# A change to a kernel

A Trainium2 kernel in raw Bass. Each change is traced through the code before it is run; then its result is given, and at the end why.

## The inputs

From the reference program:

~~~python
D_MODEL = 1024
BATCH = 1
SEQ = 1024
DEPTH = 1
DEC_BATCH = 8
DEC_SEQ = 1
PAST_LEN = 2048
PAGE_SIZE = 128
NSA_HEADS = 8
NSA_KV_HEADS = 2
NSA_HPG = NSA_HEADS // NSA_KV_HEADS
HEAD_DIM = 64
CMP_LEN = 32
CMP_STRIDE = 16
CMP_RATIO = CMP_LEN // CMP_STRIDE
CMP_HIDDEN = 256
SEL_BLOCK = 64
SEL_TOPK = 16
WINDOW = 512
Q_BLOCK = 128
SEL_BIG = 1e9
HG_HEADS = 4
HG_DK = 128
HG_DV = 128
HG_CHUNK = 64
REL_BUCKETS = 32
REL_MAX_DIST = 4096
D_FF = ((8 * D_MODEL // 3 + 127) // 128) * 128
CONV_W = 3
DN_ALPHA = (2.0 * DEPTH) ** 0.25
DN_BETA = (8.0 * DEPTH) ** -0.25
LN_EPS = 1e-5
NSA_QW = NSA_HEADS * HEAD_DIM
NSA_KVW = NSA_KV_HEADS * HEAD_DIM
HG_KW = HG_HEADS * HG_DK
HG_VW = HG_HEADS * HG_DV
IN_SIZES = (NSA_QW,) + (NSA_KVW,) * 6 + (3 * NSA_HEADS, HG_KW, HG_KW, HG_VW, HG_VW, 2 * D_MODEL)
D_IN = sum(IN_SIZES)
kernel_name = "nsa_hgrn2_parallel_deepnorm_adaln_step"
~~~

The reference program's inputs, by name, type and shape:

~~~text
x_prompt: float32 [1, 1024, 1024]
x_sample: float32 [8, 1, 1024]
cache_cmp_k: float32 [1, 160, 128, 2, 64]
cache_cmp_v: float32 [1, 160, 128, 2, 64]
cache_sel_k: float32 [1, 160, 128, 2, 64]
cache_sel_v: float32 [1, 160, 128, 2, 64]
cache_win_k: float32 [1, 8, 512, 2, 64]
cache_win_v: float32 [1, 8, 512, 2, 64]
state_hgrn: float32 [1, 8, 4, 128, 128]
state_ffn_conv: float32 [1, 8, 2, 2816]
page_table: int32 [8, 16]
c_prompt: float32 [1, 1024]
c_sample: float32 [8, 1024]
rel_table: float32 [32, 8]
hg_lower_bounds: float32 [2, 512]
w_ada: float32 [1, 1024, 6144]
b_ada: float32 [1, 6144]
w_in: float32 [1, 1024, 5400]
cmp_w1: float32 [1, 2, 2048, 256]
cmp_b1: float32 [1, 2, 256]
cmp_w2: float32 [1, 2, 256, 64]
cmp_b2: float32 [1, 2, 64]
cmp_pe: float32 [1, 2, 32, 64]
w_nsa_o: float32 [1, 512, 1024]
hg_norm_w: float32 [1, 128]
w_hg_o: float32 [1, 512, 1024]
w_out: float32 [1, 1024, 1024]
ln1_g: float32 [1, 1024]
ln1_b: float32 [1, 1024]
w_up: float32 [1, 1024, 2816]
w_gate: float32 [1, 1024, 2816]
conv_w: float32 [1, 3, 2816]
conv_b: float32 [1, 2816]
w_down: float32 [1, 2816, 1024]
ln2_g: float32 [1, 1024]
ln2_b: float32 [1, 1024]
~~~

## The kernel

This version passes the check below. Parts that the changes do not touch are left out, as marked.

~~~python
from contextlib import ExitStack
from collections import namedtuple
import math
import numpy as np
import concourse.bass as bass
from concourse import mybir
ALU = mybir.AluOpType
ACT = mybir.ActivationFunctionType
AX = mybir.AxisListType
F32 = mybir.dt.float32
F32R = mybir.dt.float32r
I32 = mybir.dt.int32
U32 = mybir.dt.uint32
P = 128
D = 1024
KD = D // P
L = 1024
NT = L // P
NB = 8
T = L + NB
# ... lines 21 to 34 left out
FF = 2816
FT = FF // P
# ... lines 37 to 88 left out
def build(nc, a, o):
# ... lines 90 to 92 left out
    def sem(name):
        if name in stores:
            return stores[name]
        held.append(nc.alloc_semaphore(name))
        return held[-1]
# ... lines 98 to 105 left out
    with ExitStack() as ctx:
        PS = ctx.enter_context(nc.psum_tensor("PS", [P, 8, 512], F32))
        m = {}
        m["ident"] = sb(ctx, "ident", [P, P])
# ... lines 110 to 116 left out
        m["x1"] = nc.dram_tensor("x1_rows", [T, D], F32)
# ... lines 118 to 120 left out
        with ExitStack() as left:
# ... lines 122 to 204 left out
            with hg:
# ... lines 206 to 218 left out
                m["E"], m["X"] = at("decays", [P, 3, L], 18592), at("X", [P, 3, L], 30880)
# ... lines 220 to 223 left out
                m["mix"] = at("mix", [P, KD, T], 33024)
                m["G1"] = at("merge_gate_1", [P, KD, T], 0)
# ... lines 226 to 232 left out
        m["h2l"] = sb(ctx, "part_lo_2", [P, KD, T], side="right")
        m["h2h"] = sb(ctx, "part_hi_2", [P, KD, T], side="right")
        def low(name, shape, offset, dt=F32):
            return nc.alloc_sbuf_tensor_at(name, shape, dt, offset=low0 + offset)
        m["ff_raw"] = low("w_raw", [P, 2, KD, 2 * P], 98976)
        m["ff_zu"], m["ff_zg"] = low("w_plain_up", [P, 2, 2, KD, P], 115360), low("w_plain_gate", [P, 2, 2, KD, P], 66048)
        for name, shape, offset in (("cw", [P, 4 * FT], low_at), ("decb", [P, FT, NB], low_at + 352), ("upl", [P, 2, FT], low_at + 1056)):
# ... lines 240 to 247 left out
    def __init__(self, eng, sem, n=0):
        self.eng, self.sem, self.n = eng, sem, n
# ... lines 250 to 259 left out
def modulation_and_norm(nc, a, o, m, PS, sem):
    ident, adaT, hTh, hTl, epsc, cT, bT, gsum = (m[x] for x in ("ident", "adaT", "hTh", "hTl", "epsc", "cT", "bT", "gsum"))
    w_dram = a["w_ada"][0].rearrange("(k p) n -> p k n", p=P)
    consts_in, c_in, x_in = sem("m_consts_in"), sem("m_c_in"), [sem("m_x_in0"), sem("m_x_in1")]
# ... lines 264 to 279 left out
    with ExitStack() as st:
# ... lines 281 to 284 left out
        hT = sb("hT", [P, KD, T])
# ... lines 286 to 294 left out
        def part(t, p):
            k, half = pieces[p]
            return t[:, :, L:T] if p == DECODE else t[:, k, 512 * half:512 * half + 512]
# ... lines 298 to 309 left out
        def _(sp):
# ... lines 311 to 320 left out
            sp.dma_start(x[:, 0:4, :], xs[:, 0:4, :]).then_inc(x_in[0], 16)
            block_in(0)
            block_in(1)
            sp.dma_start(x[:, 4:NT, :], xs[:, 4:NT, :]).then_inc(x_in[1], 16)
            sp.dma_start(x[0:NB, NT, :], a["x_sample"][:, 0, :]).then_inc(x_in[1], 16)
# ... lines 326 to 441 left out
        def _(v):
# ... lines 443 to 448 left out
            def normalized(x_part, mine):
                v.wait_ge(x_in[x_part], 16 * (x_part + 1))
# ... lines 451 to 468 left out
            def mods(pair):
                v.wait_ge(rowT_done, 2 * pair + 2)
                for q, t0 in enumerate((4 * pair, KD + 4 * pair)):
# ... lines 472 to 488 left out
            for n, p in enumerate(hi_dve):
# ... lines 490 to 514 left out
class SplitWeights:
    def __init__(self, nc, st, sem, name, width, placed=None):
        if placed is None:
            self.raw = st.enter_context(nc.sbuf_tensor(name + "_raw", [P, 2, 4, width], F32))
# ... lines 519 to 534 left out
    def low(self, pool, u, landed, cols=256):
        for s in range(2):
            pool.wait_ge(self.hi_done, 2 * u + s + 1)
            pool.wait_ge(self.raw_in[s], landed)
            k = slice(4 * s, 4 * s + 4)
            pool.tensor_tensor(r32(self.lo[:, u % 2, k, 0:cols]), self.raw[:, s, :, 0:cols], self.hi[:, u % 2, k, 0:cols],
                               ALU.subtract).then_inc(self.lo_done, 1)
    def ready(self, pe, u):
        pe.wait_ge(self.lo_done, 2 * u + 2)
def product(pe, out, left, right, tiles):
    for k in range(tiles):
        (lh, ll), (rh, rl) = left(k), right(k)
        for i, (x, y) in enumerate(((lh, rh), (lh, rl), (ll, rh))):
            last = pe.matmul(out, r32(x), r32(y), start=k + i == 0, stop=k == tiles - 1 and i == 2)
    return last
def products(pe, PS, events, weights, mm_done, even_read, odd_read, h_in=()):
    unit = -1
    for e, (u, left, right, rows, cols) in enumerate(events):
# ... lines 553 to 560 left out
W3 = T // 3
# ... lines 562 to 565 left out
def project_attention(nc, a, o, m, PS, sem):
    kv, qT, ksT, kwT, bg, ident = (m[x] for x in ("kv", "qT", "ksT", "kwT", "bg", "ident"))
    w_dram = a["w_in"][0].rearrange("(k p) n -> p k n", p=P)
    mm_done, spilled, weights = m["pa_mm"], sem("pa_spilled"), m["w_att"]
# ... lines 570 to 574 left out
    with ExitStack() as st:
# ... lines 576 to 578 left out
        for u, (z0, cols) in enumerate(units[:3]):
# ... lines 580 to 595 left out
        def _(sp):
            sp.dma_start(m["h_hi_dram"][:, :, :], m["hTh"][:, :, :]).then_inc(spilled, 16)
            sp.dma_start(m["h_lo_dram"][:, :, :], m["hTl"][:, :, :]).then_inc(spilled, 16)
            for u, (z0, cols) in enumerate(units):
# ... lines 600 to 626 left out
            for i, name in enumerate(("cmp_k", "cmp_v", "sel_k", "sel_v")):
# ... lines 628 to 632 left out
            for i, name in enumerate(("win_k", "win_v")):
# ... lines 634 to 716 left out
        def _(v):
# ... lines 718 to 728 left out
            for n, (dstT, c0, cols) in enumerate(((ksT, 0, 512), (ksT, 512, 512), (kwT, 0, 512), (kwT, 512, 512), (ksT, L, NB), (kwT, L, NB))):
                v.wait_ge(kT_done, n + 1)
                v.tensor_copy(dstT[:, c0:c0 + cols], PS[:, n, 0:cols]).then_inc(kT_read, 1)
def compress_and_decode(nc, a, o, m, PS, sem):
    ident, kcT, vc, kcTp, vcp, Qz, Qd, qT, rowsI, kv, ksT, kwT, bg, cp, da = (m[x] for x in (
        "ident", "kcT", "vc", "kcTp", "vcp", "Qz", "Qd", "qT", "rows", "kv", "ksT", "kwT", "bg", "cp", "da"))
# ... lines 735 to 766 left out
    with ExitStack() as st:
# ... lines 768 to 775 left out
        (blkmap, same, seqof, seqofT, headof, earlier, S, Z, SW, imp_ok, x3, mn, sm, coef, gd, PcT, imp, I, rank, smask, xn) = (da[x] for x in (
            "blkmap", "samegroup", "seqof", "seqof_t", "headof", "earlier", "S_sel", "first_scores", "S_win", "is_normal", "x3", "mins_dec",
            "sums_dec", "coef_dec", "gates_dec", "PcT", "imp", "imp_group", "rank_gt", "smask", "xn_dec"))
# ... lines 779 to 796 left out
        def _(sp):
            wa_dram = a["w_ada"][0].rearrange("(k p) n -> p k n", p=P)
            for n, ch in enumerate(LATE):
# ... lines 800 to 873 left out
        def _(pe):
# ... lines 875 to 933 left out
            def first_scores():
# ... lines 935 to 945 left out
                pe.matmul(PS[0:R, 3, 128:136], Qd[:, :], ksT[:, L:T], start=True, stop=True)
                pe.matmul(PS[0:R, 3, 136:144], Qd[:, :], kwT[:, L:T], start=True, stop=True)
# ... lines 948 to 995 left out
        def read_chunks(eng, odd, done):
            for k, (u, i, n, base) in enumerate(items):
# ... lines 998 to 1019 left out
        def read_keys(eng, odd, done):
            for k, (_, _, n, base) in enumerate(sel):
# ... lines 1022 to 1062 left out
        def _(v):
            own = Count(v, dve)
            for g in range(KV):
                r = slice(HD * g, HD * g + HD)
                q = qT[r, :, L:T].rearrange("p j b -> p b j")
# ... lines 1068 to 1188 left out
def decode_attention(nc, a, o, m, PS, sem):
    ident, kv, vc, Qz, rowsI, oT, da, cp = (m[x] for x in ("ident", "kv", "vc", "Qz", "rows", "oT", "da", "cp"))
# ... lines 1191 to 1212 left out
    (KwT, vw, seqof, S, Z, SW, x3, mn, sm, coef, gd, smask, PT, PTw, PcgT, XnT, xn, oR) = (da[x] for x in (
         "KwT", "vw_raw", "seqof", "S_sel", "first_scores", "S_win", "x3", "mins_dec", "sums_dec", "coef_dec", "gates_dec", "smask",
         "PT_dec", "PTw_dec", "PcgT", "XnT", "xn_dec", "o_rows_dec"))
# ... lines 1216 to 1233 left out
    def tensor(pe):
# ... lines 1235 to 1265 left out
        for i, (c0, cols) in enumerate(rev_pieces):
# ... lines 1267 to 1305 left out
    def scalar(act):
# ... lines 1307 to 1321 left out
        for n, (c0, cols) in enumerate(rev_pieces):
            act.wait_ge(rev_mm, n + 1)
            act.activation(revS[:, c0:c0 + cols], PS[0:HEADS, rev_bank[n % 2], 0:cols], ACT.Copy).then_inc(rev_read, 1)
    def vector(v):
# ... lines 1326 to 1365 left out
        for g in range(KV):
            r = slice(HD * g, HD * g + HD)
            src = PS[r, 7, 0:2 * P].rearrange("p (b h) -> p b h", h=32)[:, :, HPG * g:HPG * g + HPG]
            v.tensor_copy(oT[r, :, L:T], src.rearrange("p b j -> p j b")).then_inc(o_done, 1)
    return Programs(sync, gpsimd, tensor, scalar, vector)
def prompt_attention(nc, a, o, m, PS, sem):
    ident, kv, ksT, kwT, bg, kcTp, vcp, qT, oT = (m[x] for x in ("ident", "kv", "ksT", "kwT", "bg", "kcTp", "vcp", "qT", "oT"))
    assert L // SELB <= TOPK
# ... lines 1374 to 1382 left out
    for n, (j, i) in enumerate(steps):
# ... lines 1384 to 1399 left out
    with ExitStack() as st:
# ... lines 1401 to 1408 left out
        S_, W_, C_ = 0, L, L + WIN + P
        SW = L + WIN + 2 * P
        S = sb("scores", [P, 2, KV, SW])
# ... lines 1412 to 1456 left out
        def _(pe):
# ... lines 1458 to 1487 left out
            def transposes(n, g):
# ... lines 1489 to 1491 left out
                for G in of[n, g]:
                    bank_free(G)
                    for k, (kind, key) in enumerate(groups[G][1]):
# ... lines 1495 to 1508 left out
            def values(n):
# ... lines 1510 to 1516 left out
                for k, (kind, key) in enumerate(mine):
# ... lines 1518 to 1656 left out
def project_hgrn(nc, a, o, m, PS, sem, at, keep):
    iv, ohT, qh, kk, lf, fd, qd, kd, ident = (m[x] for x in ("iv", "ohT", "qh", "kk", "lf", "fd", "qd", "kd", "ident"))
# ... lines 1659 to 1662 left out
    mm_done, even_read, odd_read, lb_in, lb_mm, lb_ready, lb_exp, dve, sig_done, f_ready, ln_done = (sem("ph_" + x) for x in (
        "mm_done", "even_read", "odd_read", "lb_in", "lb_mm", "lb_ready", "lb_exp", "dve", "sig_done", "f_ready", "ln_done"))
    with ExitStack() as st:
# ... lines 1666 to 1676 left out
        for u, (out, h) in enumerate(heads):
# ... lines 1678 to 1772 left out
        def _(pool):
# ... lines 1774 to 1780 left out
            for J in range(3):
                pool.wait_ge(exp_done, J + 1)
                parts_over(pool)
                pool.tensor_tensor(pair_halves(X[:, J], J)[0], pair_halves(E[:, J], J)[0], pair_halves(kk[:, 0, 0:L], J)[0], ALU.mult)\
                    .then_inc(mul_done, 1)
        @block.vector
        def _(v):
            own = Count(v, dve)
            def first_difference(J):
                b0, b1 = pair_halves(lf[:, 0, 0:L], J)
# ... lines 1791 to 1809 left out
            for e in range(1, NEV, 2):
# ... lines 1811 to 1813 left out
                if e == ends[5] - 1:
# ... lines 1815 to 1819 left out
                    own(v.tensor_copy(fd[:, :, :], lf[:, :, L:T]))
                    own.wait()
                    v.tensor_copy(kd[:, :, :], kk[:, :, L:T]).then_inc(f_ready, 1)
                if e == ends[6] - 1:
                    v.wait_ge(even_read, ends[5] // 2)
                    v.wait_ge(odd_read, ends[5] // 2)
                    v.tensor_copy(qd[:, :, :], qh[:, :, L:T])
                h = (e - ends[6] - 3) // 2
                if 0 <= h < HH:
# ... lines 1829 to 1832 left out
                    if h == HH - 1:
                        v.wait_ge(scan_done, NT * HH)
                        v.tensor_scalar(nref[:, :, :], lf[:, :, 0:L].rearrange("p h (c n) -> p h c n", n=P)[:, :, :, P // 2 - 1], -1.0, None, ALU.mult)\
# ... lines 1836 to 1842 left out
                if e > ends[LAST - 1] + 3 and e % 2:
                    J = (e - ends[LAST - 1] - 4) // 2
                    v.wait_ge(exp_done, J + 1)
                    v.tensor_tensor(pair_halves(X[:, J], J)[1], pair_halves(E[:, J], J)[1], pair_halves(qh[:, 0, 0:L], J)[1], ALU.mult)\
# ... lines 1847 to 1854 left out
        last = act.activation(E[:, slot, q:q + 64], lf[:, h, q:q + 64], ACT.Exp, bias=nref[:, h, c:c + 1])
    return last
def hgrn_and_merge(nc, a, o, m, PS, sem, at):
    ident, iv, ss, qh, kk, lf, fd, qd, kd, eend, S, epsc, ohT = (m[x] for x in (
        "ident", "iv", "ss", "qh", "kk", "lf", "fd", "qd", "kd", "eend", "state", "epsc", "ohT"))
# ... lines 1860 to 1873 left out
    o_hi, o_low, mm_done, first, second, mixed = (sem("mx_" + x) for x in ("o_hi", "o_low", "mm_done", "first", "second", "mixed"))
# ... lines 1875 to 1878 left out
    with ExitStack() as st:
        E, X = m["E"], m["X"]
        Qb = at("Qb", [P, 2, L], 43168)
# ... lines 1882 to 1974 left out
        def _(pool):
            for x in range(2):
                pool.memset(att[:, x, :, :], 0.0).then_inc(att_zero, 1)
            for J in range(AHEAD, jobs):
# ... lines 1979 to 1982 left out
                q, k = qh[:, h, 0:L], kk[:, h, 0:L]
# ... lines 1984 to 2010 left out
        def _(pe):
# ... lines 2012 to 2130 left out
            for e, (u, j, n, b) in enumerate(events):
# ... lines 2132 to 2146 left out
        def _(act):
            b_end = lf[:, :, 0:L].rearrange("p h (c n) -> p h c n", n=P)[:, :, :, P - 1]
# ... lines 2149 to 2155 left out
            def exponential(J):
# ... lines 2157 to 2167 left out
                elif w == 7:
                    products_done(act, J - 3)
                    act.activation(E[:, J % 3, :], lf[:, h, 0:L], ACT.Exp).then_inc(exp_done, 1)
# ... lines 2171 to 2200 left out
            for e, (u, j, n) in enumerate(gates):
# ... lines 2202 to 2237 left out
        def _(v):
            own = Count(v, dve)
            def diff(J):
                h, w = divmod(J, 9)
                products_done(v, J - 3)
                b0, b1 = pair_halves(lf[:, h, 0:L], w)
# ... lines 2244 to 2248 left out
            def multiply(J):
# ... lines 2250 to 2255 left out
                keys = kk[:, h, 0:L]
                k_then_q = bass.AP(keys.tensor, keys.offset, [list(keys.ap[0]), [2 * half, NT << w], [half - T, 2], [1, half]])
# ... lines 2258 to 2337 left out
            d = ohT[:, :, L:T]
# ... lines 2339 to 2347 left out
            for e, (u, j, n, b) in enumerate(events):
# ... lines 2349 to 2356 left out
def plain_group(pe, PS, place, w, hh, hl, half):
    c0 = T // 2 * half
    for k in range(KD):
        for i, (wt, ht) in enumerate(((w[:, 0], hh), (w[:, 0], hl), (w[:, 1], hh))):
            for c in range(2):
                last = pe.matmul(PS[:, 2 * place + c, 0:T // 4], r32(wt[:, k, :]), r32(ht[:, k, c0 + T // 4 * c:c0 + T // 4 * c + T // 4]),
                                 start=k + i == 0, stop=k == KD - 1 and i == 2)
    return last
def output_projection(nc, a, o, m, PS, sem, low):
    ident, adaT, mix, epsc, x1, h2h, h2l, w_high, w_low = (m[x] for x in ("ident", "adaT", "mix", "epsc", "x1", "h2h", "h2l", "w_high", "w_low"))
    raw, zu, zg, cw, decb = (m[x] for x in ("ff_raw", "ff_zu", "ff_zg", "ff_cw", "ff_decb"))
    ff = m["ff_sems"]
    x_in, x1_out = ([sem(f"op_{x}{i}") for i in range(3)] for x in ("x_in", "x1_out"))
# ... lines 2370 to 2379 left out
    DQ = D // 4
    LO, HI = slice(0, 512), slice(512, D)
    with ExitStack() as st:
# ... lines 2383 to 2386 left out
        gr = low("gate_rows", [NB + 1, D], 61696)
# ... lines 2388 to 2398 left out
        decb2 = low("dec_tap", [P, FT, NB], 142176)
        old, cwR = low("conv_state_rows", [2 * NB, FF], 45312), low("conv_rows", [4 * FT, P], 141408)
# ... lines 2401 to 2409 left out
        def modulated(s):
            if s == DEC:
                hi, lo = (x[:, :, :].rearrange("p k (a n) -> p k a n", a=2)[:, :, :, L // 2:T // 2] for x in (h2h, h2l))
# ... lines 2413 to 2415 left out
        def _(sp):
            def load(s):
# ... lines 2418 to 2422 left out
                sp.dma_start(y[0:rows[s], s % 3, :], src).then_inc(x_in[s % 3], 16)
            def store(s):
# ... lines 2425 to 2428 left out
                sp.dma_start(x1[P * t:P * t + rows[s], :], y[0:rows[s], s % 3, :]).then_inc(x1_out[s % 3], 16)
            sp.dma_start(one[:, :], a["c_prompt_row"][:, :]).then_inc(one_in, 16)
            sp.dma_start(old[:, :], a["state_ffn_conv"][0].rearrange("b j f -> (b j) f")).then_inc(k_in, 16)
            sp.dma_start(cwR[0:3 * FT, :], a["conv_w"][0].rearrange("j (f p) -> (j f) p", p=P)).then_inc(k_in, 16)
            sp.dma_start(cwR[3 * FT:4 * FT, :], a["conv_b"][0].rearrange("(f p) -> f p", p=P)).then_inc(k_in, 16)
# ... lines 2434 to 2452 left out
        def _(pe):
# ... lines 2454 to 2459 left out
            def quarter_rows(s, quarter):
                half = quarter // 2
                for k in range(4 * (quarter % 2), 4 * (quarter % 2) + 4):
                    if half == 0 and k % 4 == 0:
                        pe.wait_ge(mix_lo, s + 1 if s else k // 4 + 1)
                    for i, (x_, w_) in enumerate(passes(s, k, slice(512 * half, 512 * half + 512))):
                        last = pe.matmul(PS[:, pair(s) + half, :], r32(x_), r32(w_), start=k + i == 0, stop=k == KD - 1 and i == 2)
                return last
            def gate_row():
                pe.wait_ge(one_in, 16)
                pe.wait_ge(gr_read, 1)
                for half in range(2):
                    last = pe.matmul(PS[:, 6 + half, :], one[:, :], gr[:, 512 * half:512 * half + 512], start=True, stop=True)
                last.then_inc(gb_mm, 1)
            def constants(part):
                if part == 0:
                    pe.wait_ge(k_in, 16 * 3)
                    pe.transpose(PS[:, 4, 0:4 * FT], cwR[:, :], ident[0:4 * FT, 0:4 * FT])
                for f in range(FT // 2 * part, FT // 2 * part + FT // 2):
# ... lines 2479 to 2481 left out
            def decode_rows(s):
                pe.wait_ge(xd_ready, 1)
                for k in range(KD):
                    for i, w_ in enumerate((w_high, w_low)):
                        for q in range(4):
                            last = pe.matmul(PS[32 * q:32 * q + NB, pair(s), 0:DQ], xd[:, k, :], w_[k][:, DQ * q:DQ * q + DQ],
                                             start=k + i == 0, stop=k == KD - 1 and i == 1)
                return last
            def transpose(s):
                r = rows[s]
                pe.wait_ge(norm2_done, s + 1)
                if s >= 2:
                    pe.wait_ge(h2_done, s - 1)
                    if s - 2 == LASTS:
                        pe.wait_ge(h2_half, 1)
                for k in range(KD):
                    out = PS[:, 4 + pair(s) + k // 4, P * (k % 4):P * (k % 4) + r] if s != DEC else PS[:, 4 + pair(s), NB * k:NB * k + NB]
                    last = pe.transpose(out, z[0:r, P * k:P * k + P], ident[0:r, 0:r])
                last.then_inc(tr_done, 1)
# ... lines 2501 to 2619 left out
        def _(v):
# ... lines 2621 to 2624 left out
            v.tensor_copy(xd[:, :, :], mix[:, :, L:T]).then_inc(xd_ready, 1)
# ... lines 2626 to 2628 left out
            v.tensor_copy(gr[:, :], PS[0:NB + 1, 4:6, :].rearrange("p a n -> p (a n)")).then_inc(gr_read, 1)
# ... lines 2630 to 2653 left out
            def residual_norm(s):
# ... lines 2655 to 2658 left out
                v.wait_ge(x_in[s % 3], 16 * (s // 3 + 1))
                if s == DEC:
                    for q in range(1, 4):
                        v.tensor_copy(tm[:, DQ * q:DQ * q + DQ], PS[32 * q:32 * q + NB, pair(s), 0:DQ]).then_inc(dec_moved, 1)
                    v.wait_ge(dec_moved, 3)
                v.tensor_tensor(tm, tm, gr[0:NB, :] if s == DEC else gB[:, :], ALU.mult).then_inc(gated, 1)
# ... lines 2665 to 2679 left out
            for s in range(LASTS):
# ... lines 2681 to 2683 left out
                if s == 0:
                    v.wait_ge(k_mm, 1)
                    v.tensor_copy(cw[:, :], PS[:, 4, 0:4 * FT]).then_inc(k_read, 1)
                    v.wait_ge(k_read, 1)
                    old_ps = PS[:, 5, 0:16 * FT].rearrange("p (f b j) -> p f b j", f=FT, b=NB)
                    taps = [cw[:, FT * j:FT * j + FT, None].to_broadcast([P, FT, NB]) for j in range(4)]
# ... lines 2690 to 2716 left out
GROUPS = 8 * PLAIN
UNITS = FT - 2 * PLAIN
HALF, QUART, TOK = T // 2, T // 4, L // 2
LAST_SUM = GROUPS + 7 * UNITS
ACT_BLOCKS, DOWN_BLOCKS = 7, FT // 2
def ffn(nc, a, o, m, PS, sem, low):
    ident, adaT, epsc, x1, h2h, h2l = (m[x] for x in ("ident", "adaT", "epsc", "x1", "h2h", "h2l"))
    raw, zu, zg, cw, decb, upl = (m["ff_" + x] for x in ("raw", "zu", "zg", "cw", "decb", "upl"))
    raw_in, mm_done, z_hi, z_lo = (m["ff_sems"][x] for x in ("raw_in", "mm_done", "z_hi", "z_lo"))
    NP = FT // 2
    X, Y, Z = (PS[:, 2 * s:2 * s + 2, 0:QUART] for s in range(3))
    SETS = (X, Y, Z, PS[:, 6:8, 0:QUART])
    CONV, DEC_BANK = 6, 7
# ... lines 2730 to 2732 left out
    DQ = D // 4
    P1, P6, P5, P7, P2, P4, P3 = range(7)
    D1, D2, D6, D5, D7, D3, D4 = range(7)
    with ExitStack() as st:
# ... lines 2737 to 2739 left out
        ring = low("w_ring", [P, 5, 2, 4, P], 66048)
        sw = low("w_sums", [P, 3, 4, P], 86528)
        su = low("out_sums", [P, 3, HALF], 92672)
        as0, as1 = low("act_sums_first", [P, 4, TOK], 86528), low("act_sums", [P, 4, TOK], 115360)
        wdT = low("w_down_sums", [P, 4, 512], 123552)
# ... lines 2745 to 2752 stand in the diff
        drow, misc, rows3 = low("dec_row", [P, D], 127648), low("dec_y", [P, D], 131744), low("gate_row_dec", [P, D], 135840)
        st6 = low("stats3", [P, 2, 2, 6], 141440)
        mv, sd, nb = low("mv3", [P, 2, 2], 141536), low("sd3", [P, 2], 141568), low("minus_mean", [P, 2], 141600)
        one = low("prompt_row_f", [NB + 1, P], 142016)
        act_dram = nc.dram_tensor("act_blocks", [ACT_BLOCKS, P, NP, TOK], F32)
        sum_dram = nc.dram_tensor("w_down_blocks", [4, P, NP, 512], F32)
        (drained, conv0, conv_done, gelu_done, cv_done, actd_done, as_done, kept, t_done, t_hi, t_lo, w_s, w_hi, w_lo,
         s1_read, y_read, z_read, x_read, halo, upd_done, wd_in, wd_sums, wd_kept, dec_done, dve) = (
            sem("fu_" + x) for x in (
                "drained", "conv0", "conv_done", "gelu_done", "cv_done", "actd_done", "as_done", "kept", "t_done", "t_hi", "t_lo", "w_s",
                "w_hi", "w_lo", "s1_read", "y_read", "z_read", "x_read", "halo", "upd_done", "wd_in", "wd_sums", "wd_kept", "dec_done", "dve"))
        (p_hi, a_lo, b_lo, down_done, copied, added, one_in, x_in, xd_in, g2_in, b2_in, tr_new, new_read, tr_last, last_read, gr_mm, gr_read,
         gb_mm, gb_read, dec_read, gated, dec_res, res_done, g2_copied, stat_done, std_done, rec_done, norm_done, pool_own, scaled,
         high_scaled, high_shifted) = (
            sem("fd_" + x) for x in (
                "p_hi", "a_lo", "b_lo", "down_done", "copied", "added", "one_in", "x_in", "xd_in", "g2_in", "b2_in", "tr_new", "new_read",
# ... lines 2769 to 2779 stand in the diff
        def up_all(i, h):
            return two(up[:, i, h, 2:HALF + 2])
        def cv_all(i, h):
            return two(cv[:, i, h, :])
# ... lines 2784 to 2827 left out
        def _(sp):
# ... lines 2829 to 2837 left out
            def keep(p):
                sp.wait_ge(cv_done, 4 * p + 4)
# ... lines 2840 to 2843 left out
            def load_down(j):
                if j:
                    sp.wait_ge(wd_sums, 4 * j)
                    sp.wait_ge(dec_done, 2 * j)
# ... lines 2848 to 2850 left out
            def keep_down(j):
                sp.wait_ge(wd_sums, 4 * j + 4)
                sp.dma_start(sum_dram[:, :, j, :].rearrange("i p n -> p i n"), wdT[:, :, :]).then_inc(wd_kept, 16)
            def down_operands(w):
                p, j = divmod(w, NP)
                if w >= 4:
                    sp.wait_ge(p_hi, w - 3)
                    sp.wait_ge(b_lo, w - 3)
                    if w - 4 >= 6:
                        sp.wait_ge(a_lo, w - 9)
                else:
                    sp.wait_ge(w_lo, q_of(FT - 1, P4) + 1)
                if p < 2 or p == D4:
                    sp.wait_ge(kept, 48 * (j + 1))
                else:
                    sp.wait_ge(kept, 48 * NP)
                sp.dma_start(draw[w % 4][:, 0, :], act_dram[p, :, j, :]).then_inc(p_in[w % 4], 16)
                if p in (D1, D2, D3):
                    f, c = {D1: (0, 0), D2: (1, 0), D3: (1, 1)}[p]
                    src = down_dram[:, 2 * j + f, 512 * c:512 * c + 512]
                else:
                    if p == D6:
                        sp.wait_ge(wd_kept, 16 * NP)
                    src = sum_dram[{D6: 0, D5: 1, D7: 2, D4: 3}[p], :, j, :]
                sp.dma_start(draw[w % 4][:, 1, :], src).then_inc(p_in[w % 4], 16)
            sp.dma_start(one[:, :], a["c_prompt_row"][:, :]).then_inc(one_in, 16)
            load(3)
            sp.dma_start(o["ffn_conv_s"][0, :, 0, :], a["state_ffn_conv"][0, :, 1, :]).then_inc(new_stored, 16)
# ... lines 2879 to 2885 left out
            keep_down(0)
# ... lines 2887 to 2889 left out
            keep_down(1)
            load(8)
            load(9)
            keep_down(2)
            for p in range(4, NP):
# ... lines 2895 to 2899 left out
                if p < NP - 1:
                    keep_down(p - 1)
            for w in range(4):
                down_operands(w)
            keep_down(NP - 2)
            load_down(NP - 1)
# ... lines 2906 to 2933 stand in the diff
                    sp.wait_ge(high_shifted, 1)
                if n >= 2:
                    sp.wait_ge(stored[n % 2], 16 * (n // 2))
                if t < NT:
                    sp.dma_start(o["y_p"][0, P * t:P * t + P, :], xr[:, t, :]).then_inc(stored[n % 2], 16)
# ... lines 2939 to 2946 stand in the diff
        def _(pe):
            def plain(p, gate, i, h, place):
                w = (zu, zg)[gate][:, i]
                pe.wait_ge(z_lo, 4 * p + 2 * gate + i + 1)
# ... lines 2951 to 2955 left out
            pe.wait_ge(cv_done, 1)
            plain(0, 1, 0, 1, 2)
            pe.wait_ge(cv_done, 2)
# ... lines 2959 to 2963 left out
            pe.wait_ge(cv_done, 3)
            plain(1, 0, 0, 1, 2)
            pe.wait_ge(cv_done, 4)
# ... lines 2967 to 2975 left out
            def dec(j):
                pe.wait_ge(wd_in, 16 * (j + 1))
                pe.wait_ge(actd_done, j + 1)
                for i in range(2):
                    for q in range(4):
                        last = pe.matmul(PS[32 * q:32 * q + NB, DEC_BANK, 0:DQ], actd[:, 2 * j + i, :], wdr[:, i, DQ * q:DQ * q + DQ],
                                         start=j + i == 0, stop=j == NP - 1 and i == 1)
                    last.then_inc(dec_done, 1)
            def block_product(u, pos, out, first):
# ... lines 2985 to 2988 left out
                for k in range(4):
                    for i, (w, h) in enumerate(((hi, hh), (hi, hl), (lo, hh))):
# ... lines 2991 to 2994 left out
            for u in range(2 * PLAIN, FT):
# ... lines 2996 to 2999 left out
                else:
                    pe.wait_ge(cv_done, gate_at(p - 1, (0, 0)))
# ... lines 3002 to 3004 left out
                else:
                    pe.wait_ge(cv_done, gate_at(p - 1, (1, 0)))
# ... lines 3007 to 3011 left out
                else:
                    pe.wait_ge(cv_done, gate_at(p - 1, (0, 1)))
# ... lines 3014 to 3021 left out
                if n == 0:
                    pe.wait_ge(t_lo, 8)
                    pe.wait_ge(cv_done, 4 * PLAIN)
# ... lines 3025 to 3029 left out
            def down_unit(w, t, first, last_j):
                s = slots[w % 12]
                for i, (x, y) in enumerate(((0, 1), (0, 3), (2, 1))):
# ... lines 3033 to 3035 left out
            def operands(w):
                pe.wait_ge(b_lo, w + 1)
                if w >= 6:
                    pe.wait_ge(a_lo, w - 5)
# ... lines 3040 to 3061 stand in the diff
                        last = pe.matmul(PS[:, 4 + half, :], one[:, :], gr[:, 512 * half:512 * half + 512], start=True, stop=True)
                    last.then_inc(gb_mm, 1)
            pe.wait_ge(cv_done, gate_at(NP - 1, (0, 0)))
            for p in range(7):
# ... lines 3066 to 3071 stand in the diff
                elif p == D5:
                    pe.wait_ge(added, 4)
                elif p == D7:
                    pe.wait_ge(copied, 8)
# ... lines 3076 to 3079 left out
                bank0, first = (4 if p in (D2, D5, D3) else 0), p in (D1, D2, D5)
                if p < D4:
                    for j in range(NP):
                        w = d_of(p, j)
                        operands(w)
                        for t in range(4):
                            if w == 0 and t == 2:
                                pe.wait_ge(cv_done, gate_at(NP - 1, (1, 0)))
                            last = down_unit(w, bank0 + t, first and j == 0, j == NP - 1)
                        last.then_inc(down_done, 1)
                        if w == 0:
                            pe.wait_ge(cv_done, 4 * NP)
# ... lines 3092 to 3100 left out
        def _(act):
            def drain(p, i, h, n, place):
                act.wait_ge(mm_done, n)
                if p:
                    act.wait_ge(conv_done, conv_at(p - 1, (i, h)))
                    act.wait_ge(upd_done, p)
# ... lines 3107 to 3112 left out
            def first_tap(p, i, h):
                f = 2 * p + i
                dst = cv[:, i, h, 0:TOK] if p < PLAIN else PS[:, CONV, :]
                if p == PLAIN and (i, h) == (0, 0):
                    act.wait_ge(cv_done, 4 * PLAIN)
# ... lines 3118 to 3132 left out
                act.activation(dst, up[:, i, h, 0:TOK], ACT.Identity, bias=cw[:, 3 * FT + f:3 * FT + f + 1],
                               scale=cw[:, f:f + 1]).then_inc(conv0, 1)
            def gelu(p, i, h):
# ... lines 3136 to 3138 left out
                else:
                    act.wait_ge(kept, 48 * p)
                    act.activation(cv[:, i, h, 0:TOK], PS[:, CONV, :], ACT.Gelu_apprx_tanh).then_inc(gelu_done, 1)
# ... lines 3142 to 3159 left out
                    act.wait_ge(mm_done, 14 if q < 3 else 16)
                act.activation(r32(ring[:, (q + 4) % 5, 0]), w_block(u, pos), ACT.Copy).then_inc(w_hi, 1)
            def down_high(w):
                raw_landed(act, w)
                if w < 6:
# ... lines 3165 to 3178 stand in the diff
            drain(0, 0, 0, 1, 0)
            drain(0, 1, 0, 2, 1)
            first_tap(0, 0, 0)
            first_tap(0, 1, 0)
            gelu(0, 0, 0)
# ... lines 3184 to 3217 left out
            for u in range(2 * PLAIN, FT):
                p, gate = u // 2, u % 2
                for pos in range(7):
                    if pos == P1:
# ... lines 3222 to 3224 left out
                        else:
                            act.wait_ge(cv_done, gate_at(p - 1, (1, 0)))
                        act.activation(two(su[:, 0, :]), X, ACT.Copy).then_inc(s1_read, 1)
                    if pos == P2 and not gate:
                        act.wait_ge(mm_done, sums(u, P2))
                        act.wait_ge(upd_done, p)
# ... lines 3231 to 3240 left out
                        gelu(p, 1, 1)
                        first_tap(p, 0, 1)
                    if gate and pos == P1:
                        gelu(p, 0, 1)
                    if u == FT - 1 and pos >= P5 and pos <= P2:
# ... lines 3246 to 3251 stand in the diff
                    act.activation(acc[:, x, half, :], PS[:, bank, :], ACT.Copy).then_inc(copied, 1)
            for w in range(6, 7 * NP):
                down_high(w)
                p, j = divmod(w, NP)
                if j == NP - 1 and p - 1 in (D1, D6, D5):
# ... lines 3257 to 3259 left out
            act.activation(PS[:, DEC_BANK, :], g2[:, HI], ACT.Copy).then_inc(g2_copied, 1)
            for n, t in enumerate(TILES):
                q, b = ROW[t], n % 2
                y = xr[:, t, :] if t < NT else dec_y
# ... lines 3264 to 3268 left out
        def _(pool):
# ... lines 3270 to 3306 left out
            def down_sums(j):
                pool.wait_ge(wd_in, 16 * (j + 1))
                if j:
                    pool.wait_ge(wd_kept, 16 * j)
# ... lines 3311 to 3328 left out
            for u in range(2 * PLAIN, FT):
# ... lines 3330 to 3345 left out
            def down_low(w):
                pool.wait_ge(p_hi, w + 1)
                raw_landed(pool, w)
                s, d = slots[w % 12], draw[w % 4]
                if w < 6:
                    pool.tensor_tensor(r32(s[:, 2:4, :]), d[:, :, :], s[:, 0:2, :], ALU.subtract).then_inc(b_lo, 1)
                else:
                    pool.tensor_tensor(r32(s[:, 3, :]), d[:, 1, :], s[:, 1, :], ALU.subtract).then_inc(b_lo, 1)
            def gate_half(t, half, ready):
                pool.wait_ge(added, ready)
                pool.wait_ge(gb_read, 1)
                pool.tensor_tensor(acc[:, t, half, :], acc[:, t, half, :], gB[:, 512 * half:512 * half + 512], ALU.mult).then_inc(gated, 1)
# ... lines 3358 to 3364 stand in the diff
                if p == D4 and 1 <= j <= 4:
                    gate_half(3 + j, 1, 4 + j)
            for t in range(4):
                gate_half(t, 1, 8 + t + 1)
            pool.wait_ge(g2_in, 16)
            pool.wait_ge(b2_in, 16)
            for n, t in enumerate(TILES):
                q = ROW[t]
                y = xr[:, t, :] if t < NT else dec_y
# ... lines 3374 to 3386 left out
        def _(v):
# ... lines 3388 to 3391 left out
            def taps(p, i, h):
                f = 2 * p + i
                c = cv[:, i, h, 0:TOK] if p < PLAIN else PS[:, CONV, :]
# ... lines 3395 to 3397 left out
                own(v.scalar_tensor_tensor(cv[:, i, h, TOK:HALF], up[:, i, h, HALF - 2:HALF + 2], cw[:, 2 * FT + f:2 * FT + f + 1],
                                           decb[:, f, NB // 2 * h:NB // 2 * h + NB // 2], ALU.mult, ALU.add))
                own.then(v.scalar_tensor_tensor(c, up[:, i, h, 1:TOK + 1], cw[:, FT + f:FT + f + 1], c, ALU.mult, ALU.add))
                v.scalar_tensor_tensor(c, up[:, i, h, 2:TOK + 2], cw[:, 2 * FT + f:2 * FT + f + 1], c, ALU.mult, ALU.add).then_inc(conv_done, 1)
            def ups(p):
                own(v.tensor_copy(upl[:, :, 2 * p:2 * p + 2].rearrange("p j f -> p f j"), up[:, :, 1, TOK:TOK + 2]))
                v.tensor_copy(upd[:, 2 * p:2 * p + 2, :].rearrange("p f (h n) -> p f h n", h=2), up[:, :, :, TOK + 2:HALF + 2]).then_inc(upd_done, 1)
            def plain_gate(p, i, h, n, place):
                v.wait_ge(mm_done, n)
                v.wait_ge(gelu_done, gelu_at(p, (i, h)))
                v.tensor_tensor(cv_all(i, h), cv_all(i, h), SETS[place], ALU.mult).then_inc(cv_done, 1)
            def act_sums(p):
                v.wait_ge(cv_done, 4 * p + 4)
# ... lines 3411 to 3486 left out
            for u in range(2 * PLAIN, FT):
# ... lines 3488 to 3509 left out
                else:
# ... lines 3511 to 3513 left out
                    v.tensor_tensor(cv_all(1, 1), cv_all(1, 1), u3, ALU.mult).then_inc(cv_done, 1)
                    v.wait_ge(mm_done, sums(u, P2))
                    v.tensor_tensor(cv_all(0, 0), cv_all(0, 0), X, ALU.mult).then_inc(cv_done, 1)
                    v.wait_ge(mm_done, sums(u, P4))
                    own.then(v.tensor_tensor(Y, Y, s1, ALU.add))
                    v.tensor_tensor(cv_all(1, 0), cv_all(1, 0), Y, ALU.mult).then_inc(cv_done, 1)
                    v.wait_ge(mm_done, sums(u, P3))
                    own.then(v.tensor_tensor(Z, Z, u2, ALU.add))
                    v.wait_ge(gelu_done, gelu_at(p, (0, 1)))
                    v.tensor_tensor(cv_all(0, 1), cv_all(0, 1), Z, ALU.mult).then_inc(cv_done, 1)
                    act_sums(p)
# ... lines 3525 to 3533 stand in the diff
                v.tensor_tensor(r32(slots[w % 12][:, 2, :]), draw[w % 4][:, 0, :], slots[w % 12][:, 0, :], ALU.subtract).then_inc(a_lo, 1)
            def add(t, half, bank, count):
                v.wait_ge(copied, count)
                v.tensor_tensor(acc[:, t, half, :], acc[:, t, half, :], PS[:, bank, :], ALU.add).then_inc(added, 1)
            residuals = Count(v, res_done)
# ... lines 3539 to 3566 stand in the diff
            v.tensor_copy(gB[:, :], PS[:, 4:6, :].rearrange("p a n -> p (a n)")).then_inc(gb_read, 1)
            v.wait_ge(gr_read, 1)
            own(v.tensor_copy(dec_gate, gr[0:NB, :]))
            v.wait_ge(dec_read, 4)
            own.wait()
            own.then(v.tensor_tensor(dec_row, dec_row, dec_gate, ALU.mult))
            for w in range(12, 7 * NP):
                down_low(w)
# ... lines 3575 to 3586 left out
            def statistics(n, t, half):
                y = xr[:, t, 512 * half:512 * half + 512] if t < NT else dec_y[:, 512 * half:512 * half + 512]
                own(v.bn_stats(st6[ROW[t], n % 2, half, :], y))
            def scale_high(n, t):
                q = ROW[t]
                y = xr[:, t, HI] if t < NT else dec_y[:, HI]
                v.wait_ge(norm_done, n + 1)
                v.tensor_tensor(y, y, PS[q, DEC_BANK, :], ALU.mult).then_inc(high_scaled, 1)
# ... lines 3595 to 3606 left out
            v.wait_ge(xd_in, 16)
            own.then(v.scalar_tensor_tensor(dec_y, dec_y, ALPHA, dec_row, ALU.mult, ALU.add))
# ... lines 3609 to 3614 left out
            for n, t in enumerate(TILES):
# ... lines 3616 to 3619 left out
                else:
                    v.wait_ge(down_done, NP * 6 + t - 3)
                    own.then(v.tensor_tensor(acc[:, t, 0, :], PS[:, t - 4, :], gB[:, LO], ALU.mult))
                    y = xr[:, t, LO]
                    residuals(v.scalar_tensor_tensor(y, y, ALPHA, acc[:, t, 0, :], ALU.mult, ALU.add))
# ... lines 3625 to 3631 left out
            v.tensor_tensor(xr[:, NT - 1, HI], xr[:, NT - 1, HI], b2[:, HI], ALU.add).then_inc(high_shifted, 1)
_OUTS = [
    ("y_p", (1, L, D)), ("y_s", (NB, 1, D)),
    ("cmp_k_p", (1, 1, L, KV, HD)), ("cmp_v_p", (1, 1, L, KV, HD)), ("sel_k_p", (1, 1, L, KV, HD)),
    ("sel_v_p", (1, 1, L, KV, HD)), ("win_k_p", (1, 1, WIN, KV, HD)), ("win_v_p", (1, 1, WIN, KV, HD)),
    ("hgrn_p", (1, 1, HH, DK, DV)), ("ffn_conv_p", (1, 1, 2, FF)),
    ("cmp_k_s", (1, NB, 1, KV, HD)), ("cmp_v_s", (1, NB, 1, KV, HD)), ("sel_k_s", (1, NB, 1, KV, HD)),
    ("sel_v_s", (1, NB, 1, KV, HD)), ("win_k_s", (1, NB, WIN, KV, HD)), ("win_v_s", (1, NB, WIN, KV, HD)),
    ("hgrn_s", (1, NB, HH, DK, DV)), ("ffn_conv_s", (1, NB, 2, FF)),
# ... lines 3641 to 3653 left out
~~~

## The check

Each version is built for the chip and then run in the instruction-level simulator with its race detector on. The run must end, and the outputs must be finite and agree with the reference within bounds. A version can fail by a data race, a semaphore race, a deadlock, NaN or inf, wrong values, a read of memory that it has not written, or a refusal by the build. The simulator fills memory that was never written with NaN and refuses most reads of bytes that still belong to an earlier tile.

## Change 1, to the kernel above

~~~diff
--- before.py
+++ after.py
@@ -2745,8 +2745,8 @@
         up = low("up_sb", [P, 2, 2, HALF + 2], 131744)
         upd = low("up_dec", [P, FT, NB], 140032)
         actd = low("act_dec", [P, FT, NB], 140736)
-        slots = [low(f"down_parts{i}", [P, 4, 512], 16512 * (i // 2) + 8192 * (i % 2) if i < 6 else 49536 + 8192 * (i - 6))
-                 for i in range(12)]
+        slots = [low(f"down_parts{i}", [P, 4, 512], x) for i, x in enumerate(
+            [16512 * (i // 2) + 8192 * (i % 2) for i in range(6)] + [49536 + 8192 * i for i in (3, 4, 5, 0, 1, 2)])]
         draw = [low(f"down_raw{i}", [P, 2, 512], 98976 + 4096 * i) for i in range(4)]
         acc, xr = low("down_sum", [P, NT, 2, 512], 143232), low("x1_rows_sb", [P, NT, D], 176000)
         gB, g2, b2 = low("gate_prompt_f", [P, D], 115360), low("ln2_g_sb", [P, D], 119456), low("ln2_b_sb", [P, D], 123552)
@@ -2769,11 +2769,12 @@
                 "tr_last", "last_read", "gr_mm", "gr_read", "gb_mm", "gb_read", "dec_read", "gated", "dec_res", "res_done", "g2_copied",
                 "stat_done", "std_done", "rec_done", "norm_done", "pool_own", "scaled", "high_scaled", "high_shifted"))
         p_in = [sem(f"fd_p_in{i}") for i in range(4)]
-        new_out = [sem(f"fd_new_out{i}") for i in range(2)]
+        new_out = sem("fd_new_out")
         new_stored, stored = sem("fu_stored"), [sem("fd_stored0"), sem("fd_stored1")]
         DR = slice(64, 64 + NB)
         dec_row, dec_gate, dec_y = drow[DR, :], rows3[DR, :], misc[DR, :]
-        newR, lastR, gr = misc[32:32 + NB, :], rows3[0:2 * FT, 0:P], drow[0:NB + 1, :]
+        newR = acc[0:NB, 4:8, :, :].rearrange("p t h n -> p (t h n)")[:, 0:FF]
+        lastR, gr = rows3[0:2 * FT, 0:P], drow[0:NB + 1, :]
         block = st.enter_context(nc.Block())
         def two(ap):
             return ap.rearrange("p (c n) -> p c n", c=2)
@@ -2906,28 +2907,28 @@
             for w in (4, 5):
                 down_operands(w)
             keep(NP - 1)
-            for w in (6, 7):
+            for w in range(6, NP * 7):
                 down_operands(w)
-            keep_down(NP - 1)
-            sp.wait_ge(mm_done, LAST_SUM)
-            sp.dma_start(xr[:, :, :], x1[0:L, :].rearrange("(t p) n -> p t n", p=P)).then_inc(x_in, 16)
-            for w in range(8, NP * 7):
-                down_operands(w)
-                if w == 8:
+                if w == 9:
+                    keep_down(NP - 1)
+                if w == 14:
+                    sp.wait_ge(new_read, 6)
+                    sp.dma_start(o["ffn_conv_s"][0, :, 1, :], newR).then_inc(new_out, 16)
+                    sp.wait_ge(last_read, 1)
+                    sp.dma_start(o["ffn_conv_p"][0, 0].rearrange("j (f p) -> (j f) p", p=P), lastR[:, :]).then_inc(new_stored, 16)
+                if 15 <= w < 15 + NT:
+                    t = w - 15
+                    sp.wait_ge(mm_done, LAST_SUM)
+                    sp.dma_start(xr[:, t, :], x1[P * t:P * t + P, :]).then_inc(x_in, 16)
+                if w == 23:
+                    sp.wait_ge(upd_done, NP)
+                    sp.dma_start(dec_y, x1[L:T, :]).then_inc(xd_in, 16)
+                if w == 24:
                     sp.wait_ge(wd_kept, 16 * NP)
                     sp.wait_ge(kept, 48 * NP)
                     sp.dma_start(g2[:, :], a["ln2_g"].to_broadcast([P, D])).then_inc(g2_in, 16)
+                if w == 26:
                     sp.dma_start(b2[:, :], a["ln2_b"].to_broadcast([P, D])).then_inc(b2_in, 16)
-                if 8 <= w < 14:
-                    n = w - 8
-                    f = min(FT, 4 * n + 4) - 4 * n
-                    sp.wait_ge(new_read, n + 1)
-                    sp.dma_start(o["ffn_conv_s"][0, :, 1, 512 * n:512 * n + P * f], newR[:, 512 * (n % 2):512 * (n % 2) + P * f]).then_inc(new_out[n % 2], 16)
-                if w == 16:
-                    sp.wait_ge(last_read, 1)
-                    sp.dma_start(o["ffn_conv_p"][0, 0].rearrange("j (f p) -> (j f) p", p=P), lastR[:, :]).then_inc(new_stored, 16)
-                    sp.wait_ge(upd_done, NP)
-                    sp.dma_start(dec_y, x1[L:T, :]).then_inc(xd_in, 16)
             for n, t in enumerate(TILES):
                 sp.wait_ge(scaled, n + 1)
                 if t == NT - 1:
@@ -2939,8 +2940,7 @@
                 else:
                     sp.dma_start(o["y_s"][:, 0, :], dec_y).then_inc(stored[n % 2], 16)
             sp.wait_ge(new_stored, 32)
-            for s in range(2):
-                sp.wait_ge(new_out[s], 48)
+            sp.wait_ge(new_out, 16)
             sp.wait_ge(stored[0], 16 * (NT // 2 + 1))
             sp.wait_ge(stored[1], 16 * (NT // 2))
         @block.tensor
@@ -3040,22 +3040,23 @@
             def between(w):
                 if w == 0:
                     dec(NP - 1)
-                if 1 <= w < 7:
-                    n = w - 1
-                    pe.wait_ge(upd_done, NP)
-                    if n:
-                        pe.wait_ge(new_read, n)
-                    for f in range(4 * n, min(FT, 4 * n + 4)):
-                        last = pe.transpose(PS[0:NB, CONV, P * (f % 4):P * (f % 4) + P], upd[:, f, :], ident[:, :])
-                    last.then_inc(tr_new, 1)
-                if w == 2:
-                    pe.transpose(PS[0:2 * FT, 4, 0:P], upl[:, :, :].rearrange("p j f -> p (j f)"), ident[:, :]).then_inc(tr_last, 1)
-                if w == 4:
-                    pe.wait_ge(last_read, 1)
+                if w in (1, 5):
+                    if w == 5:
+                        pe.wait_ge(new_read, 3)
+                    else:
+                        pe.wait_ge(upd_done, NP)
+                    for n in range(3 * (w // 5), 3 * (w // 5) + 3):
+                        for f in range(4 * n, min(FT, 4 * n + 4)):
+                            last = pe.transpose(PS[0:NB, 4 + n % 3, P * (f % 4):P * (f % 4) + P], upd[:, f, :], ident[:, :])
+                        last.then_inc(tr_new, 1)
+                if w == 5:
+                    pe.transpose(PS[0:2 * FT, 6, 384:512], upl[:, :, :].rearrange("p j f -> p (j f)"), ident[:, :]).then_inc(tr_last, 1)
+                if w == 7:
+                    pe.wait_ge(new_read, 5)
                     for k in range(KD):
                         last = pe.transpose(PS[0:NB + 1, 4 + k // 4, P * (k % 4):P * (k % 4) + P], adaT[:, 5 * KD + k, :], ident[:, :])
                     last.then_inc(gr_mm, 1)
-                if w == 8:
+                if w == 9:
                     pe.wait_ge(one_in, 16)
                     pe.wait_ge(gr_read, 1)
                     for half in range(2):
@@ -3066,6 +3067,7 @@
                 if p == D2:
                     pe.wait_ge(gb_read, 1)
                     pe.wait_ge(new_read, 6)
+                    pe.wait_ge(last_read, 1)
                     pe.wait_ge(dec_read, 4)
                 elif p == D6:
                     pe.wait_ge(copied, 4)
@@ -3165,14 +3167,13 @@
                     act.wait_ge(mm_done, sums(FT - 1, (P6, P5, P7)[w // 2]))
                 elif w < 12:
                     act.wait_ge(mm_done, LAST_SUM)
-                    if w < 8:
+                    act.wait_ge(cv_done, 4 * NP)
+                    if w in (9, 10):
                         act.wait_ge(kept, 48 * NP)
                         act.wait_ge(actd_done, NP)
-                    if w in (7, 8):
+                    if w in (10, 11):
                         act.wait_ge(dec_done, FT)
                         act.wait_ge(wd_sums, 4 * NP)
-                    if w >= 10:
-                        act.wait_ge(cv_done, 4 * NP)
                 else:
                     act.wait_ge(down_done, w - 11)
                 act.activation(r32(slots[w % 12][:, 0:2, :]), draw[w % 4][:, :, :], ACT.Copy).then_inc(p_hi, 1)
@@ -3246,6 +3247,8 @@
                         down_high(2 * (pos - P5))
                         down_high(2 * (pos - P5) + 1)
             def copies(p):
+                if p == D5:
+                    act.wait_ge(new_out, 16)
                 for t in range(4):
                     act.wait_ge(down_done, NP * (p + 1))
                     bank, (x, half) = (t, (t, 0)) if p == D1 else (t, (t, 1)) if p == D6 else (4 + t, (4 + t, 1))
@@ -3358,7 +3361,7 @@
             for w in range(7 * NP):
                 down_low(w)
                 p, j = divmod(w, NP)
-                if w == 5:
+                if w == 7:
                     down_sums(NP - 1)
                 if p == D5 and 1 <= j <= 4:
                     gate_half(j - 1, 0, j)
@@ -3525,9 +3528,7 @@
             def new_rows(n):
                 cols = P * (min(FT, 4 * n + 4) - 4 * n)
                 v.wait_ge(tr_new, n + 1)
-                if n >= 2:
-                    v.wait_ge(new_out[n % 2], 16 * (n // 2))
-                v.tensor_copy(newR[:, 512 * (n % 2):512 * (n % 2) + cols], PS[0:NB, CONV, 0:cols]).then_inc(new_read, 1)
+                v.tensor_copy(newR[:, 512 * n:512 * n + cols], PS[0:NB, 4 + n % 3, 0:cols]).then_inc(new_read, 1)
             def down_low(w):
                 v.wait_ge(p_hi, w + 1)
                 raw_landed(v, w)
@@ -3539,28 +3540,26 @@
             def residual(t, half, count):
                 y = xr[:, t, 512 * half:512 * half + 512]
                 v.wait_ge(gated, count)
-                v.wait_ge(x_in, 16)
+                v.wait_ge(x_in, 16 * NT)
                 residuals(v.scalar_tensor_tensor(y, y, ALPHA, acc[:, t, half, :], ALU.mult, ALU.add))
             v.wait_ge(upd_done, NP)
-            new_rows(0)
+            for n in range(3):
+                new_rows(n)
+            down_low(6)
+            down_low(7)
+            v.wait_ge(dec_done, FT)
+            v.wait_ge(wd_kept, 16 * NP)
+            for q in range(4):
+                v.tensor_copy(dec_row[:, DQ * q:DQ * q + DQ], PS[32 * q:32 * q + NB, DEC_BANK, 0:DQ]).then_inc(dec_read, 1)
+            down_low(8)
+            for n in range(3, 6):
+                new_rows(n)
             v.wait_ge(tr_last, 1)
-            v.tensor_copy(lastR, PS[0:2 * FT, 4, 0:P]).then_inc(last_read, 1)
-            new_rows(1)
-            down_low(6)
-            new_rows(2)
-            down_low(7)
-            new_rows(3)
-            down_low(8)
-            new_rows(4)
-            v.wait_ge(wd_kept, 16 * NP)
+            v.tensor_copy(lastR, PS[0:2 * FT, 6, 384:512]).then_inc(last_read, 1)
+            down_low(9)
             v.wait_ge(gr_mm, 1)
             v.tensor_copy(gr, PS[0:NB + 1, 4:6, :].rearrange("p a n -> p (a n)")).then_inc(gr_read, 1)
-            down_low(9)
-            v.wait_ge(dec_done, FT)
-            for q in range(4):
-                v.tensor_copy(dec_row[:, DQ * q:DQ * q + DQ], PS[32 * q:32 * q + NB, DEC_BANK, 0:DQ]).then_inc(dec_read, 1)
             down_low(10)
-            new_rows(5)
             down_low(11)
             v.wait_ge(kept, 48 * NP)
             v.wait_ge(gb_mm, 1)
~~~

### Trace

1. The diff in order.
 - `slots`: the addresses of slots 6..11 rotate to 74112, 82304, 90496, 49536, 57728, 65920.
 - `new_out` becomes one semaphore. `newR` moves from `misc` to `acc[0:NB, 4:8]`.
 - sync: one loop `w` 6..76. `keep_down(NP - 1)` moves to w=9, the row stores to w=14, the x1 loads (one per t) to w=15..22, `dec_y` to 23, g2 to 24, b2 to 26.
 - sync tail: one wait on `new_out` at 16.
 - PE `between`: new-row transposes go to banks 4, 5, 6 at w=1 and w=5. The `upl` transpose goes to bank 6, columns 384:512. Gate rows move to w=7 and 9.
 - PE D2 gains a `last_read` wait.
 - ACT `down_high` guards are regrouped. `copies(D5)` waits `new_out`.
 - Pool: `down_sums(NP - 1)` moves after w=7.
 - Vector: `new_rows`, the `x_in` count and the order of the copies change.

2. Slots. Each slot is 4*512*4 = 8192 bytes.
 - Slot 6 is [74112, 82304), inside `ring` (66048..86528).
 - Slot 7 is [82304, 90496): ring tail, `sw`, `as0`.
 - Slot 8 is [90496, 98688): `sw`, `as0` tail, `su` (92672..98864).
 - Slots 9 to 11 take 49536..74112.
 
 Can ACT overwrite `su` while Vector still reads it? `act.wait_ge(cv_done, 4 * NP)` now precedes every w of 6..11. The last `cv_done` follows the last printed use of `su` sums on Vector's chain, and `mm_done` at LAST_SUM covers PE's ring reads. Closed. The declarations at 49536..66048 are left out. Their guards (`kept`, `actd_done` at w=9, 10; `dec_done`, `wd_sums` at 10, 11) moved with the addresses from the old w=6..8.

3. `newR`. `acc` is at 143232, 4096 bytes per t, so `newR` spans 159616..170880 (2816*4 = 11264).
 - `x1` rows start at 176000, so there is no overlap with `xr`.
 - Could h2 parts on the right side still be read there? `new_rows(0)` waits `tr_new`, which PE raises at w=1, after its FFN products. The Trainium skill's TensorE page says MATMULs start and complete in program order, so those reads are over.
 - The first later writer is `copies(D5)`: it writes `acc[:, 4 + t, 1]` and waits `new_out` 16. D1 and D6 copies write t 0..3.
 - The store at w=14 waits `new_read` 6, so all six pieces are written. Closed.

4. Deadlock over `keep_down(NP - 1)`.
 - It waits `wd_sums` 44 after sync has issued w=9. Issuing w=9 needs `p_hi` 6 and `b_lo` 6.
 - Pool raises the last sums after `down_low(7)`, needing `p_hi` 8. ACT gives that from raw 7 (already issued), LAST_SUM and `cv_done` 44.
 - ACT at w=10 needs `dec_done` 22, raised by `dec(NP - 1)` in `between(0)`, and `wd_sums` 44.
 - Sync w=10 needs `a_lo` 1, from Vector's `down_low(6)`, after `new_rows` 0..2, which need `tr_new` 3 from PE's w=1.
 - Vector then waits `wd_kept` 176, fed by the store just traced.
 - Sync w=14 needs `a_lo` 5, Vector's `down_low(10)`. That stands after `gr`, which needs PE's w=7. PE's w=7 waits `new_read` 5, fed by `tr_new` from w=5.
 
 No cycle appears.

5. Does `dec_row` overwrite live bytes? `drow` 127648..131744 lies within `wdT` (123552..131744). Vector waits `wd_kept` 16*NP before both `dec_row` and `gr`. `gr` is partitions 0..8 and `dec_row` 64..71. Closed.

6. Loads.
 - Eight DMAs put 128 on `x_in`, and `residual` waits 16*8 = 128, the full count, so the Trainium skill's rule about partial completion is met.
 - `dec_y` waits `upd_done`.
 - g2 (over the `as1` bytes) waits `kept`, b2 (over `wdT`) follows `wd_kept` in the same queue. These close.

7. PSUM at w=1. Rows n=0, 1, 2 go to banks 4, 5, 6 while D1 uses 0..3. PE has waited `cv_done` 44 after w=0, so the Z reads (banks 4, 5) and the GELU reads of bank 6 are over. Vector's copy of n reads bank 4+n, and PE writes a later bank. Clean.

8. PSUM at w=5. `pe.wait_ge(new_read, 3)` frees the three banks. n=3 writes bank 4, n=4 bank 5, n=5 writes bank 6 columns 0:256 (f = 20, 21), and `last.then_inc(tr_new, 1)` makes it 6. The next printed PE instruction is `pe.transpose(PS[0:2 * FT, 6, 384:512], ...)`: partitions 0..43 of bank 6, with no wait between.
 - Vector's `new_rows(5)` does `v.wait_ge(tr_new, n + 1)`, then reads `PS[0:NB, 4 + n % 3, 0:cols]`: partitions 0..7, bank 6, columns 0:256.
 - Does anything order that read against the `upl` transpose? Vector waits `tr_last` only after `new_rows(5)`. PE waits `new_read` 5 only at w=7, and `new_read` 6 at D2. Neither stands between the two.
 - Columns are disjoint, but the Trainium skill's PSUM page says TensorE writing while VectorE reads one bank and 32-partition quadrant collides even at disjoint columns, and that guarding is by bank and quadrant. Both touch quadrant 0 of bank 6.
 - The removed code put `upl` in bank 4 while the rows used bank 6, so this pairing is new.

9. Would timing hide it? Vector copies n=3 and n=4 first, each up to 512 columns, while PE needs only a few short transposes to finish `upl`. On a likely schedule the transpose ends before Vector reads n=5. A happens-before check by bank would still see an unordered pair. A check by bytes, or by actual overlap, would not.

10. Remaining banks. Gate rows at w=7 use banks 4 and 5, freed by `new_read` 5. gB at w=9 follows `gr_read`. D2 (banks 4..7) waits `gb_read`, `new_read` 6, `last_read` and `dec_read` 4. `lastR` reads bank 6 after `tr_last`. All ordered.

11. Weighing. Slots, stores, loads and the wait chain close. One place stays open: the `upl` transpose into bank 6 beside Vector's copy of row group 5, a bank conflict that no semaphore orders. It breaks the bank rule on paper, though actual overlap is unlikely. The forecast is a report of a PSUM bank race there, with a real chance of passing if the detector works by bytes or by time.

Verdict before the run: it fails with a data race (chance of passing: 40 in 100).

### Result

The version failed with a data race.

~~~text
PsumBankConflict: PSUM bank conflict (core 0): DVE READ(PS) and the earlier PE WRITE(PS) both use PSUM bank 6, partitions 0-31, and nothing orders them: the earlier instruction is PE instruction #12104 and engine DVE is only synchronized with PE instructions through #12103.
Prior Instruction I-20576 :  PE Matmult out=[dt.float32@PS_set+3456:[[4096, 44], [1, 128]]] in=[dt.float32@ident_set:[[128, 128], [1, 128]], dt.float32@ff_upl_14371_set:[[44, 128], [1, 44]]] start_tensor_calc=True stop_tensor_calc=True is_transpose=True tile_size=(128, 64) tile_position=(0, 0)  update:S[fd_tr_last]++1
Current Instruction I-24513 : DVE TensorCopy wait:S[fd_tr_new]>=6 out=[dt.float32@down_sum_15799_set+6656:[[8192, 8], [1, 256]]] in=[dt.float32@PS_set+3072:[[4096, 8], [1, 256]]]  update:S[fd_new_read]++1
~~~

## Trying a fix

Step 8 already found this fault. Prior I-20576 is its `upl` transpose, PE #12104 on bank 6, raising `fd_tr_last`. Current I-24513 is `new_rows(5)`, whose `fd_tr_new` >= 6 reaches only #12103. The repair tried here puts the transpose before the increment that Vector awaits, so it moves ahead of the w=5 row loop.

~~~diff
--- before.py
+++ after.py
@@ -3044,4 +3044,5 @@
                     if w == 5:
                         pe.wait_ge(new_read, 3)
+                        pe.transpose(PS[0:2 * FT, 6, 384:512], upl[:, :, :].rearrange("p j f -> p (j f)"), ident[:, :]).then_inc(tr_last, 1)
                     else:
                         pe.wait_ge(upd_done, NP)
@@ -3050,6 +3051,4 @@
                             last = pe.transpose(PS[0:NB, 4 + n % 3, P * (f % 4):P * (f % 4) + P], upd[:, f, :], ident[:, :])
                         last.then_inc(tr_new, 1)
-                if w == 5:
-                    pe.transpose(PS[0:2 * FT, 6, 384:512], upl[:, :, :].rearrange("p j f -> p (j f)"), ident[:, :]).then_inc(tr_last, 1)
                 if w == 7:
                     pe.wait_ge(new_read, 5)
~~~

`new_read` 3 ends the older read of bank 6 before the `upl` transpose, and `tr_new` 6 then covers every w=5 write there. The row transposes use columns 0:256, so the data at 384:512 stays for `lastR`, and D2 still waits `last_read`. Semaphore totals stay the same and no wait is added, so no new cycle arises. The remaining risk is a second fault hidden behind this one, such as a moved slot over a left-out tensor. Chance of passing: 84 in 100.

The patched version passed the check.

The run confirms that issuing the `upl` transpose ahead of the row groups clears the report, and it shows no second fault; the patched version was not run on a chip. The patch cures the fault: the `tr_new` 6 that Vector already awaits now covers that write. It adds no wait and gives up no part of the change. By the printed code, another place would be w=7, with `pe.wait_ge(new_read, 6)` ahead of the transpose; that was not run.

## Why change 1 failed

The deciding rule is on the Trainium skill's PSUM page and in the message: two engines on one bank and 32-partition quadrant need ordering, disjoint columns or not. Before the change, `upl` went to bank 4 while the row groups used `CONV`, bank 6.

A chip is exposed too: the PSUM page says such an overlap raises `PSUM_COLLISION` and returns wrong read data, without arbitration. Whether the two would meet in time is not run.

The trace in hindsight. The forecast was right, and step 8 decided it. Recounted and holding: slot 8 at 90496 to 98688, `newR` at 159616 to 170880, `wd_sums` 44, `wd_kept` 176, `a_lo` 5 before `w` = 14. The result settles the doubt in step 9: the checker orders by bank and partition group, so disjoint columns did not excuse the pair. The claim there that overlap is unlikely was a guess at timing and stays not run. Step 2 rested in part on left-out declarations. The patched version keeps the rest of change 1, so the closings of steps 2 to 7 and 10 met no objection in that check.

To carry over. When a change moves a PE write into a PSUM bank and 32-partition quadrant that Vector reads, check that Vector's waits cover that write, for example through a semaphore raised by that write or a later PE one, or that PE's waits cover Vector's read before the write. An increment on the instruction just before it, with no such wait, leaves the write unordered, even at disjoint columns.
